# A change to a kernel

A Trainium2 kernel in raw Bass. Each change is traced through the code before it is run; then its result is given, and at the end why.

## The inputs

From the reference program:

~~~python
D_MODEL = 1024
BATCH = 1
SEQ = 512
DEPTH = 2
HEAD_DIM = 128
N_Q_HEADS = D_MODEL // HEAD_DIM
N_KV_HEADS = N_Q_HEADS // 4
W_ATT = N_Q_HEADS * HEAD_DIM
W_KV = N_KV_HEADS * HEAD_DIM
W_SC = D_MODEL
SC_WIDTH = 3
W_CF = D_MODEL
CF_WIDTH = 31
GRID_W = 64
Q_BLOCK = 128
ROPE_THETA = 10000.0
RMS_EPS = 1e-6
LN_EPS = 1e-5
SPLITS = (W_SC, W_SC, W_SC, W_SC,
          W_ATT, W_KV, W_KV, W_ATT,
          W_CF, W_CF, W_CF,
          D_MODEL, D_MODEL, D_MODEL)
P_IN = sum(SPLITS)
kernel_name = "hybrid_conv_gqa_conformer_encoder"
_drawn_inputs = setup_inputs
def setup_inputs(seed: int = 0) -> dict:
    key = jax.random.key(seed)
    ks = jax.random.split(key, 16)
    f32 = jnp.float32
    L, D = DEPTH, D_MODEL
    def nrm(k, shape, scale):
        return jax.random.normal(k, shape, f32) * scale
    return {
        "x": nrm(ks[0], (BATCH, SEQ, D), 1.0),
        "norm_pre": 1.0 + nrm(ks[1], (L, D), 0.05),
        "norm_post": 1.0 + nrm(ks[2], (L, D), 0.05),
        "w_in": nrm(ks[3], (L, D, P_IN), D ** -0.5),
        "conv_a_w": nrm(ks[4], (L, SC_WIDTH, W_SC), SC_WIDTH ** -0.5),
        "q_norm": 1.0 + nrm(ks[5], (L, HEAD_DIM), 0.05),
        "k_norm": 1.0 + nrm(ks[6], (L, HEAD_DIM), 0.05),
        "conv_c_w": nrm(ks[7], (L, CF_WIDTH, W_CF), CF_WIDTH ** -0.5),
        "conv_c_b": nrm(ks[8], (L, W_CF), 0.02),
        "ln_c_g": 1.0 + nrm(ks[9], (L, W_CF), 0.05),
        "ln_c_b": nrm(ks[10], (L, W_CF), 0.02),
        "w_out_a": nrm(ks[11], (L, W_SC, D), W_SC ** -0.5),
        "w_out_b": nrm(ks[12], (L, W_ATT, D), W_ATT ** -0.5),
        "w_out_c": nrm(ks[13], (L, W_CF, D), W_CF ** -0.5),
        "w_o": nrm(ks[14], (L, D, D), D ** -0.5),
    }
def setup_inputs(seed=0):
    import zlib
    import numpy as np
    out = dict(_drawn_inputs(seed))
    spreads = {}
    factors = {'q_norm': 8.0, 'k_norm': 8.0, 'ln_c_b': 4.606}
    for name, (base, spread) in spreads.items():
        noise = np.random.default_rng([zlib.crc32(name.encode()), seed]).standard_normal(out[name].shape)
        drawn = base * np.exp(spread * noise) if base else spread * noise
        out[name] = __import__('jax').numpy.asarray(drawn.astype(out[name].dtype))
    for name, factor in factors.items():
        out[name] = (out[name] * factor).astype(out[name].dtype)
    return out
~~~

## The kernel

This version passes the check below. Parts that the changes do not touch are left out, as marked.

~~~python
from contextlib import ExitStack
import numpy as np
import concourse.bass as bass
from concourse import mybir
from concourse.alu_op_type import AluOpType as ALU
F32 = mybir.dt.float32
F32R = mybir.dt.float32r
ACT = mybir.ActivationFunctionType
AX_X = mybir.AxisListType.X
P = 128
D = 1024
SEQ = 512
DEPTH = 2
KC = D // P
TB = SEQ // P
HEADS = KC
KV_HEADS = 2
GROUP = HEADS // KV_HEADS
TAPS_A, TAPS_C = 3, 31
PAD_A, PAD_C = TAPS_A // 2, TAPS_C // 2
RMS_EPS, LN_EPS = 1e-6, 1e-5
# ... lines 22 to 26 left out
UNIT_TILES = ("q", "a_c", "a_x", "a_b", "a_g", "b_g", "c_v", "c_u")
UT = len(UNIT_TILES)
GROUP_SLABS = 2 + GROUP * UT
GROUP_USES = TB + GROUP * UT
SLAB_A = KV_HEADS * GROUP_SLABS
USE_A = KV_HEADS * GROUP_USES
SLAB_B, USE_B = SLAB_A + 2 * KC, USE_A + 2 * KC
# ... lines 34 to 42 stand in the diff
PC_BIAS = PC_C + (KC + 1) * TAPS_C
PC_A = PC_BIAS + KC + 1
PC_LNG = PC_A + KC * TAPS_A
# ... lines 46 to 55 left out
    for gate, out in (("m_a", "w_out_a"), ("m_b", "w_out_b")):
# ... lines 57 to 64 left out
def encoder_kernel(nc, x, slabs, params, pre_gain, post_gain, ident, rot, cos, sin, residual, out):
    with ExitStack() as ctx:
        def sb(name, shape, dt=F32, where=ctx):
            return where.enter_context(nc.sbuf_tensor(name, shape, dt))
        def sem(name):
            return ctx.enter_context(nc.semaphore(name))
# ... lines 71 to 78 stand in the diff
        xres = cc[:, 1:KC + 1, :].rearrange("p (t a) n -> p t (a n)", t=TB)
        raw = sb("raw", [P, 2, KC, P])
        w_hi, w_lo = sb("w_hi", [P, 2, KC, P], F32R), sb("w_lo", [P, 2, KC, P], F32R)
        with ExitStack() as attention_time:
            k_hi, k_lo = (sb(n, [P, SEQ], F32R, attention_time) for n in ("k_hi", "k_lo"))
# ... lines 84 to 91 stand in the diff
        first_hi, first_lo = (a[:].rearrange("p a (b n) -> p (a b) n", n=P) for a in (pt_hi, pt_lo))
# ... lines 93 to 106 stand in the diff
        ca = sb("ca", [P, 2, SEQ])
        val = sb("val", [P, SEQ])
        bval = sb("bval", [P, SEQ])
# ... lines 110 to 113 left out
        ones = sb("ones", [P, 1])
        ln_eps = sb("ln_eps", [P, 1])
        half_neg = sb("half_neg", [P, TB])
# ... lines 117 to 123 stand in the diff
        const_ld, ident_ld, rot_ld, saved, store = sem("const_ld"), sem("ident_ld"), sem("rot_ld"), sem("saved"), sem("store")
        xr_ld = [sem(f"xr_ld{t}") for t in range(TB)]
        pre_ld, post_ld = sem("pre_ld"), sem("post_ld")
        slab_ld = [sem(f"slab_ld{i}") for i in range(2)]
        hi_ready, lo_ready = sem("hi_ready"), sem("lo_ready")
        mm_done = sem("mm_done")
        taken = [sem(f"taken{i}") for i in range(BANKS)]
        setup = sem("setup")
        rot_ready, par_ld, taps_ready = sem("rot_ready"), sem("par_ld"), sem("taps_ready")
        x_ready, x_sq, x_ms, x_r, xn_ready, x_tr, h_hi_ready, h_lo_ready = (
            sem(n) for n in ("x_ready", "x_sq", "x_ms", "x_r", "xn_ready", "x_tr", "h_hi_ready", "h_lo_ready"))
# ... lines 135 to 140 left out
        pt_tr, pt_hi_ready, pt_lo_ready, pv_done = (sem(n) for n in ("pt_tr", "pt_hi_ready", "pt_lo_ready", "pv_done"))
        b_tanh, b_val, b_hi, b_lo = (sem(n) for n in ("b_tanh", "b_val", "b_hi", "b_lo"))
        a_conv, a_tanh, a_val, a_hi, a_lo = (
            sem(n) for n in ("a_conv", "a_tanh", "a_val", "a_hi", "a_lo"))
        c_step, c_ready, c_summed = sem("c_step"), sem("c_ready"), sem("c_summed")
        m_tanh, m_val, y_ready, y_hi, y_lo = (sem(n) for n in ("m_tanh", "m_val", "y_ready", "y_hi", "y_lo"))
        ln_mean, ln_xc, ln_sq, ln_sum, ln_var, ln_sd, ln_r = (
# ... lines 148 to 154 stand in the diff
            return turns + b // BANKS + 2
# ... lines 156 to 165 stand in the diff
            pool.memset(mean_w[:], 1.0 / D).then_inc(setup, 1)
            pool.memset(half_neg[:], -0.5).then_inc(setup, 1)
            pool.memset(ln_eps[:], LN_EPS).then_inc(setup, 1)
            pool.memset(upad[:], 0.0).then_inc(setup, 1)
            pool.memset(axpad[:], 0.0).then_inc(setup, 1)
            pool.memset(rs[:, 0:1], 0.0).then_inc(lo_ready, 2)
            pool.memset(rs[:, 1:2], 0.0).then_inc(mm_done, 2)
# ... lines 173 to 177 left out
            pool.tensor_copy(rot_r[:], rot_f).then_inc(rot_ready, 1)
            def lo(base, s, hi_part=None, to=None):
                if to is None:
                    hi_part, to = w_hi[:, s % 2], w_lo[:, s % 2]
                pool.wait_ge(hi_ready, base + s + 1)
                pool.tensor_tensor(to, raw[:, s % 2], hi_part.bitcast(F32), ALU.subtract)\
                    .then_inc(lo_ready, 1)
# ... lines 185 to 197 stand in the diff
                    with pool.Fori(0, GROUP) as i:
# ... lines 199 to 216 stand in the diff
                act.dma_start(xres[:, t, :], x[t * P:(t + 1) * P, :]).then_inc(xr_ld[t], 16)
                if t == 0:
                    act.dma_start(rot_f, rot).then_inc(rot_ld, 16)
                    act.dma_start(gpre[:], pre_gain[0].broadcast_to((P, D))).then_inc(pre_ld, 16)
                    act.dma_start(ident_sb[:], ident).then_inc(ident_ld, 16)
# ... lines 222 to 263 stand in the diff
                        turns = l * LAYER_TURNS + g * (GROUP_USES // BANKS) + i * (UT // BANKS) + 1
                        u = l * HEADS + g * GROUP + i
                        j = g * GROUP + i
                        rope = kg * (GROUP + 1) + i + 1
                        def exps(t):
                            act.wait_ge(s_nb, u * TB + t + 1)
                            act.activation(probs[:, t, :], ps_s[:], ACT.Exp, bias=nb[:, t:t + 1],
                                           scale=srq[:, t:t + 1], accum_out=rs[:, t:t + 1]).then_inc(s_exp, 1)
# ... lines 272 to 292 left out
                        hi(base, 5, use)
                        exps(2)
                        exps(3)
# ... lines 296 to 302 stand in the diff
                        act.wait_ge(a_val, u + 1)
                        act.activation(p1_hi[:, j, :], val[:], ACT.Copy, scale=0.5).then_inc(a_hi, 1)
                        pt_part(2)
                        hi(base, 8, use)
# ... lines 307 to 320 stand in the diff
                        for s in range(2):
                            hi(base, 2 * s + 2, use)
                            act.wait_ge(taken[(2 * s + 3) % BANKS], taken_at(turns, 2 * s - 1))
                            act.activation(gate[:], bank[2 * s][:], ACT.Tanh, scale=0.5).then_inc(taken[2 * s], 1)
                            if squares:
                                act.wait_ge(ln_xc, l * KC + jj * 2 + s + 1)
                                act.wait_ge(ln_sum, l * (KC + 1) + jj * 2 + 1)
                                act.activation(sq[:, s, :], cc[:, jj * 2 + s + 1, :], ACT.Square).then_inc(ln_sq, 1)
                            hi(base, 2 * s + 3, use)
# ... lines 330 to 335 left out
                base = l * LAYER_SLABS + SLAB_G
                use = l * LAYER_USES + USE_G + 2
                for c in range(KC):
# ... lines 339 to 344 left out
                    if c:
                        act.wait_ge(taken[(c - 1) % BANKS], taken_at(l * LAYER_TURNS + USE_G // BANKS, c - 1))
                    act.activation(gate[:], bank[c % BANKS][:], ACT.Tanh, scale=0.5).then_inc(g_t, 1)
                    act.wait_ge(n_v, n + 1)
                    act.activation(p1_hi[:, c, :], bval[:], ACT.Copy, scale=0.25).then_inc(n_hi, 1)
# ... lines 350 to 373 stand in the diff
            pe.wait_ge(ident_ld, 16)
            def product(out, k, hi_a, lo_a, hi_b, lo_b, first, last):
                pe.matmul(out, hi_a, hi_b, start=first, stop=False)
                pe.matmul(out, hi_a, lo_b, start=False, stop=False)
                return pe.matmul(out, lo_a, hi_b, start=False, stop=last)
            def half_tile(slab, s, turns, b, act_hi, act_lo, part, ready=None, slab_hi=None, slab_lo=None):
# ... lines 380 to 387 left out
                for k in range(part * KC // 2, (part + 1) * KC // 2):
                    mm = product(out, k, slab_hi[:, k, :], slab_lo[:, k, :], act_hi[:, k, :], act_lo[:, k, :],
                                 k == 0, k == KC - 1)
                if part == 1:
                    mm.then_inc(mm_done, 1)
# ... lines 393 to 423 stand in the diff
                        pe.matmul(ps_t[:], rot_r[:], g_hi[:], start=True, stop=False)
                        pe.matmul(ps_t[:], rot_r[:], g_lo[:], start=False, stop=True).then_inc(rot_done, 1)
                    def unit(i, first):
                        base = l * LAYER_SLABS + g * GROUP_SLABS + i * UT + 2
                        turns = l * LAYER_TURNS + g * (GROUP_USES // BANKS) + i * (UT // BANKS) + 1
# ... lines 429 to 435 stand in the diff
                            ts = slice(t * P, (t + 1) * P)
                            if t == 0:
                                pe.wait_ge(q_ms, u + 1)
                            else:
                                pe.wait_ge(s_exp, u * TB + t)
                            product(ps_s[:], 0, r_hi[:, ts], r_lo[:, ts], k_hi[:], k_lo[:], True, True).then_inc(s_done, 1)
                        def turn(b):
# ... lines 443 to 446 left out
                            for t in range(TB):
                                mm = pe.transpose(ps_t[:, t * P:(t + 1) * P], probs[:, t, b * P:(b + 1) * P], ident_sb[:])
# ... lines 449 to 455 left out
                        if first:
                            pe.wait_ge(k_norm, kg + 1)
                            for t in range(TB):
                                mm = pe.transpose(ps_t[:, t * P:(t + 1) * P], k_raw[:, t, :], ident_sb[:])
                            mm.then_inc(k_tr, 1)
                        part(1, 0)
                        if first:
# ... lines 463 to 475 stand in the diff
                            part(2, 0)
                        part(2, 1)
                        scores(0)
                        part(3, 0)
# ... lines 480 to 496 left out
                        part(7, 0)
                        pv(3)
                        part(7, 1)
# ... lines 500 to 505 stand in the diff
                        turns = l * LAYER_TURNS + use_at // BANKS + jj
                        for s in range(2):
                            tile(base, 2 * s, turns, 2 * s)
                            half_tile(base, 2 * s + 1, turns, 2 * s + 1, in_hi, in_lo, 0, (ready, value - KC // 2))
# ... lines 510 to 515 left out
                pe.matmul(ps_s[:], mean_w[:], c_sum, start=True, stop=True).then_inc(ln_var, 1)
                with pe.Fori(0, 2) as jj:
                    for c in range(KC // 2):
                        tile(l * LAYER_SLABS + SLAB_G + jj * 4, c, l * LAYER_TURNS + USE_G // BANKS + jj, c)
# ... lines 520 to 537 stand in the diff
            for t in range(TB):
                dve.wait_ge(xr_ld[t], 16)
                dve.memset(ri[:, t:t + 1], 0.0).then_inc(x_ready, 1)
# ... lines 541 to 543 left out
            def conv_c(n, chunk, turns):
                first = n * TAPS_C
# ... lines 546 to 550 left out
                for m in range(TAPS_C):
# ... lines 552 to 560 left out
                    else:
                        to = (ps_c if m % 2 == 0 else acc1)[:]
                        dve.wait_ge(c_step, first + m - 1)
                        dve.scalar_tensor_tensor(to, source, w, to, ALU.mult, ALU.add).then_inc(c_step, 1)
                    yield
                dve.wait_ge(c_step, first + TAPS_C)
# ... lines 567 to 604 stand in the diff
                    for t in range(TB):
                        k_scaled = dve.tensor_scalar(k_raw[:, t, :], k_raw[:, t, :], rk[:, t:t + 1], None, ALU.mult)
# ... lines 607 to 623 left out
                    def unit(i, first):
# ... lines 625 to 721 left out
                        dve.wait_ge(taken[2], taken_at(turns, 6))
                        dve.wait_ge(mm_done, use + 8)
                        dve.scalar_tensor_tensor(upad[:, PAD_C:PAD_C + SEQ], gate[:], 1.0, bank[3][:], ALU.add, ALU.mult)\
                            .then_inc(taken[3], 1)
# ... lines 726 to 731 stand in the diff
                        turns = l * LAYER_TURNS + use_at // BANKS + jj
                        for s in range(2):
                            j = jj * 2 + s
                            if n == 1:
                                dve.tensor_tensor(cc[:, j + 1, :], cc[:, j + 1, :], ps_o[:], ALU.subtract).then_inc(ln_xc, 1)
                            dve.wait_ge(taken[2 * s], taken_at(turns, 2 * s))
                            dve.wait_ge(mm_done, use + 2 * s + 2)
                            to = y[:, j, :] if n == 0 else bval[:]
# ... lines 740 to 776 left out
                for c in range(KC):
# ... lines 778 to 784 left out
                    dve.scalar_tensor_tensor(val[:], gate[:], 1.0, bank[c % BANKS][:], ALU.add, ALU.mult)\
                        .then_inc(taken[c % BANKS], 1)
                    dve.wait_ge(n_s, n + 1)
                    dve.wait_ge(taken[c % BANKS], taken_at(l * LAYER_TURNS + USE_G // BANKS, c))
                    dve.tensor_tensor(bval[:], val[:], ca[:, 0, :], ALU.mult).then_inc(n_v, 1)
                    dve.wait_ge(n_hi, n + 1)
# ... lines 791 to 815 stand in the diff
    tokens = np.arange(SEQ)
    pos = np.stack([tokens // GRID_W, tokens % GRID_W]).astype(np.float32)
    angle = (inv_freq[None, :, None] * pos[:, None, :]).astype(np.float32)
# ... lines 819 to 829 left out
def kernel(**inputs):
    import concourse.bacc as bacc
    from concourse.bass_utils import run_bass_kernel_spmd
    a = {k: np.asarray(v) for k, v in inputs.items()}
# ... lines 834 to 841 stand in the diff
    by_chunk = lambda v: v.reshape(DEPTH, -1, KC, P).transpose(0, 3, 2, 1)
    params[:DEPTH, :, PC_C + TAPS_C:PC_BIAS] = by_chunk(a["conv_c_w"]).reshape(DEPTH, P, -1)
    params[:DEPTH, :, PC_BIAS + 1:PC_A] = by_chunk(a["conv_c_b"])[..., 0]
# ... lines 845 to 857 left out
    residual = nc.dram_tensor("residual", (SEQ, D), F32).ap()
# ... lines 859 to 862 left out
~~~

## The check

Each version is built for the chip and then run in the instruction-level simulator with its race detector on. The run must end, and the outputs must be finite and agree with the reference within bounds. A version can fail by a data race, a semaphore race, a deadlock, NaN or inf, wrong values, a read of memory that it has not written, or a refusal by the build. The simulator fills memory that was never written with NaN and refuses most reads of bytes that still belong to an earlier tile.

## Change 1, to the kernel above

~~~diff
--- before.py
+++ after.py
@@ -34,9 +34,10 @@
 SLAB_G, USE_G = SLAB_B + 2 * KC, USE_B + 2 * KC
 SLAB_C, USE_C = SLAB_G + KC, USE_G + KC
 SLAB_O, USE_O = SLAB_C + 2 * KC, USE_C + 2 * KC
-QUARTERS = 4
+HALVES = 2
 LAYER_SLABS = SLAB_O + KC
-LAYER_USES = USE_O + QUARTERS * TB
+O_ORDER = ((0, 0), (1, 0), (0, 1), (1, 1), (2, 0), (2, 1), (3, 0), (3, 1))
+LAYER_USES = USE_O + len(O_ORDER)
 BANKS = 4
 LAYER_TURNS = LAYER_USES // BANKS
 PC_C = 0
@@ -71,8 +72,7 @@
         h_hi, h_lo = sb("h_hi", [P, KC, SEQ], F32R), sb("h_lo", [P, KC, SEQ], F32R)
         with ExitStack() as p1_time:
             p1_hi, p1_lo = (sb(n, [P, KC, SEQ], F32R, p1_time) for n in ("p1_hi", "p1_lo"))
-        alt_hi, alt_lo = sb("alt_hi", [P, 2, KC, P], F32R), sb("alt_lo", [P, 2, KC, P], F32R)
-        sb("p1_rest", [P, KC, SEQ])
+        alt_hi, alt_lo = sb("alt_hi", [P, 4, KC, P], F32R), sb("alt_lo", [P, 4, KC, P], F32R)
         p2_hi, p2_lo = sb("p2_hi", [P, KC, SEQ], F32R), sb("p2_lo", [P, KC, SEQ], F32R)
         cc = sb("cc", [P, KC + 1, SEQ])
         c_sum = cc[:, 0, :]
@@ -84,8 +84,10 @@
             v_hi, v_lo = (sb(n, [P, TB, P], F32R, attention_time) for n in ("v_hi", "v_lo"))
             probs = sb("probs", [P, TB, SEQ], F32, attention_time)
             pt_hi, pt_lo = (sb(n, [P, 2, SEQ], F32R, attention_time) for n in ("pt_hi", "pt_lo"))
-            g_hi, g_lo = (sb(n, [P, SEQ], F32R, attention_time) for n in ("g_hi", "g_lo"))
-            r_hi, r_lo = (sb(n, [P, SEQ], F32R, attention_time) for n in ("r_hi", "r_lo"))
+            with ExitStack() as rotation_time:
+                g_hi, g_lo = (sb(n, [P, SEQ], F32R, rotation_time) for n in ("g_hi", "g_lo"))
+                r_hi, r_lo = (sb(n, [P, SEQ], F32R, rotation_time) for n in ("r_hi", "r_lo"))
+            last_hi, last_lo = (sb(n, [P, KC, P], F32R, attention_time) for n in ("last_hi", "last_lo"))
             rope1, rope2 = (sb(n, [P, SEQ], F32, attention_time) for n in ("rope1", "rope2"))
         k_raw = probs[:, 0, :].rearrange("p (t n) -> p t n", t=TB)
         k_junk = probs[:, 1, 0:P]
@@ -93,14 +95,19 @@
         with ExitStack() as y_time:
             y = sb("y", [P, KC, SEQ], F32, y_time)
             sq = sb("sq", [P, 2, SEQ], F32, y_time)
-        xn = sb("xn", [P, 2, D])
-        junk = sb("junk", [P, 2 * D])
-        yo = sb("yo", [P, TB, D])
-        rot_f = sb("attention_rest", [P, 2 * SEQ])[:, 0:P]
+            o_hi, o_lo = (sb(n, [P, 2, KC, P], F32R, y_time) for n in ("o_hi", "o_lo"))
+        xn0 = sb("xn0", [P, D])
+        yo = sb("yo", [P, 2, D])
+        xn1 = sb("xn1", [P, D])
+        xn = (xn0, xn1)
+        junk = sb("junk", [P, D])
+        sb("attention_rest", [P, 4 * D])
+        gpost = sb("gpost", [P, D])
+        rot_f = gpost[:, 0:P]
         cos_sb, sin_sb = sb("cos_sb", [P, SEQ]), sb("sin_sb", [P, SEQ])
         upad = sb("upad", [P, SEQ + 2 * PAD_C])
         axpad = sb("axpad", [P, SEQ + 2 * PAD_A])
-        gpre, gpost = sb("gpre", [P, D]), sb("gpost", [P, D])
+        gpre = sb("gpre", [P, D])
         acc1 = sb("acc1", [P, SEQ])
         gate = sb("gate", [P, SEQ])
         ac_sb = sb("ac_sb", [P, SEQ])
@@ -117,7 +124,8 @@
         ss_x, ms_x, rx = (sb(n, [P, TB]) for n in ("ss_x", "ms_x", "rx"))
         ss_k, ms_k, rk = (sb(n, [P, TB]) for n in ("ss_k", "ms_k", "rk"))
         ms_q, rq, srq = (sb(n, [P, TB]) for n in ("ms_q", "rq", "srq"))
-        ss_o, so, ms_o, ro = sb("ss_o", [P, TB, QUARTERS]), sb("so", [P, TB]), sb("ms_o", [P, TB]), sb("ro", [P, TB])
+        ss_o = sb("ss_o", [P, TB, HALVES])
+        half_ms, ms_o, ro = (sb(n, [P, TB]) for n in ("half_ms", "ms_o", "ro"))
         mx, nb, rs, ri = (sb(n, [P, TB]) for n in ("mx", "nb", "rs", "ri"))
         bank = [ctx.enter_context(nc.psum_tensor(f"bank{i}", [P, SEQ], F32)) for i in range(BANKS)]
         ps_s, ps_t, ps_o, ps_c = (ctx.enter_context(nc.psum_tensor(n, [P, SEQ], F32)) for n in ("ps_s", "ps_t", "ps_o", "ps_c"))
@@ -148,7 +156,7 @@
             sem(n) for n in ("ln_mean", "ln_xc", "ln_sq", "ln_sum", "ln_var", "ln_sd", "ln_r"))
         n_z, n_n, n_t, n_s, g_t, n_v, n_hi, n_lo = (
             sem(n) for n in ("n_z", "n_n", "n_t", "n_s", "g_t", "n_v", "n_hi", "n_lo"))
-        o_sq, o_ss, o_ms, o_r, o_scaled = (sem(n) for n in ("o_sq", "o_ss", "o_ms", "o_r", "o_scaled"))
+        o_sq, o_half, o_ms, o_r, o_scaled = (sem(n) for n in ("o_sq", "o_half", "o_ms", "o_r", "o_scaled"))
         def free_at(turns, b):
             return turns + b // BANKS + 1
         def taken_at(turns, b):
@@ -156,10 +164,14 @@
         block = ctx.enter_context(nc.Block())
         @block.sync
         def _(sp):
-            with sp.Fori(0, DEPTH * LAYER_SLABS // 2) as n2:
+            with sp.Fori(0, DEPTH * LAYER_SLABS // 2 + 1) as n2:
                 for s in range(2):
                     sp.wait_ge(lo_ready, n2 * 2 + s + 1)
                     sp.dma_start(raw[:, s, :, :], slabs[n2, s]).then_inc(slab_ld[s], 16)
+            for t in range(TB):
+                sp.wait_ge(x_ready, DEPTH * TB + t + 1)
+                sp.dma_start(out[t * P:(t + 1) * P, :], xres[:, t, :]).then_inc(store, 16)
+            sp.wait_ge(store, TB * 16)
         @block.gpsimd
         def _(pool):
             pool.memset(ones[:], 1.0).then_inc(setup, 1)
@@ -185,13 +197,17 @@
             def power(ready, value, out, ms, done):
                 pool.wait_ge(ready, value)
                 pool.tensor_tensor(out, ms, half_neg[:, 0:out.shape[1]], ALU.pow).then_inc(done, 1)
+            def x_power(n, t):
+                power(x_ms, n * TB + t + 1, rx[:, t:t + 1], ms_x[:, t:t + 1], x_r)
+            def first_slabs(base):
+                lo(base, 0)
+                lo(base, 1)
+            for t in range(3):
+                x_power(0, t)
+            first_slabs(0)
             with pool.Fori(0, DEPTH) as l:
-                for t in range(TB):
-                    if t == 2:
-                        for s in range(2):
-                            lo(l * LAYER_SLABS, s)
-                    power(x_ms, l * TB + t + 1, rx[:, t:t + 1], ms_x[:, t:t + 1], x_r)
-                with pool.Fori(0, KV_HEADS) as g:
+                x_power(l, 3)
+                def group(g):
                     lo(l * LAYER_SLABS + g * GROUP_SLABS + 2, 0, first_hi, first_lo)
                     lo(l * LAYER_SLABS + g * GROUP_SLABS + 2, 1)
                     power(k_ms, l * KV_HEADS + g + 1, rk[:], ms_k[:], k_r)
@@ -199,18 +215,34 @@
                         base = l * LAYER_SLABS + g * GROUP_SLABS + i * UT + 2
                         u = l * HEADS + g * GROUP + i
                         for s in range(2, UT + 2):
-                            lo(base, s)
+                            own = (last_hi[:], last_lo[:]) if s == UT - 1 else ()
+                            lo(base, s, *own)
                             if s == 2:
                                 power(q_ms, u + 1, rq[:], ms_q[:], q_r)
-                with pool.Fori(0, (SLAB_O - SLAB_A) // 2) as j:
+                group(0)
+                with pool.Fori(1, KV_HEADS) as g:
+                    group(g)
+                with pool.Fori(0, (SLAB_O - SLAB_A) // 2 - 1) as j:
                     for s in range(2):
                         lo(l * LAYER_SLABS + SLAB_A + 2 + j * 2, s)
-                for q in range(1, QUARTERS):
-                    for s in range(2):
-                        hl = (None, None) if q % 2 == 0 else (alt_hi[:, s], alt_lo[:, s])
-                        lo(l * LAYER_SLABS + SLAB_O + 2 * q, s, *hl)
-                for t in range(TB):
+                o_base = l * LAYER_SLABS + SLAB_O
+                for s in range(KC):
+                    if s // 2 == 0:
+                        lo(o_base, s, o_hi[:, s], o_lo[:, s])
+                    elif s // 2 == 1:
+                        lo(o_base, s)
+                    else:
+                        lo(o_base, s, alt_hi[:, s - 4], alt_lo[:, s - 4])
+                def o_power(t):
                     power(o_ms, l * TB + t + 1, ro[:, t:t + 1], ms_o[:, t:t + 1], o_r)
+                o_power(0)
+                o_power(1)
+                x_power(l + 1, 0)
+                x_power(l + 1, 1)
+                o_power(2)
+                x_power(l + 1, 2)
+                first_slabs((l + 1) * LAYER_SLABS)
+                o_power(3)
         @block.scalar
         def _(act):
             for t in range(TB):
@@ -222,42 +254,54 @@
             act.dma_start(cos_sb[:], cos).then_inc(const_ld, 16)
             act.dma_start(sin_sb[:], sin).then_inc(const_ld, 16)
             act.dma_start(par[:], params[0]).then_inc(par_ld, 16)
+            def split(base, s, to=None):
+                act.wait_ge(slab_ld[s % 2], base * 8 + (s // 2 + 1) * 16)
+                act.activation(w_hi[:, s % 2] if to is None else to, raw[:, s % 2], ACT.Copy).then_inc(hi_ready, 1)
             def hi(base, s, use, to=None):
-                act.wait_ge(slab_ld[s % 2], base * 8 + (s // 2 + 1) * 16)
                 act.wait_ge(mm_done, use + (s - 1))
-                act.activation(w_hi[:, s % 2] if to is None else to, raw[:, s % 2], ACT.Copy).then_inc(hi_ready, 1)
-            with act.Fori(0, DEPTH) as l:
-                for t in range(TB):
-                    if t == 2:
-                        for s in range(2):
-                            hi(l * LAYER_SLABS, s, l * LAYER_USES + 2)
-                    act.wait_ge(x_ready, l * TB + t + 1)
-                    if t:
-                        act.wait_ge(x_sq, l * TB + t)
-                    act.activation(junk[:, 0:D], xres[:, t, :], ACT.Square, accum_out=ss_x[:, t:t + 1]).then_inc(x_sq, 1)
-                act.dma_start(residual.rearrange("(t p) n -> p t n", p=P), xres).then_inc(saved, 16)
-                act.wait_ge(par_ld, l * 16 + 16)
-                for n in range(2 * TB):
-                    t, half = n // 2, n % 2
-                    bank_t = (ps_t if half == 0 else ps_s)[:].rearrange("p (c n) -> p c n", c=KC // 2)
-                    act.wait_ge(x_tr, l * 2 * TB + n + 1)
+                split(base, s, to)
+            def x_squares(n, t):
+                act.wait_ge(x_ready, n * TB + t + 1)
+                act.activation(junk[:], xres[:, t, :], ACT.Square, accum_out=ss_x[:, t:t + 1]).then_inc(x_sq, 1)
+            def h_parts(n, t):
+                for half in range(2):
+                    bank_t = (ps_t, ps_s)[half][:].rearrange("p (c n) -> p c n", c=KC // 2)
+                    act.wait_ge(x_tr, n * 2 * TB + 2 * t + half + 1)
                     act.activation(h_hi[:, half * 4:half * 4 + 4, t * P:(t + 1) * P], bank_t, ACT.Copy)\
                         .then_inc(h_hi_ready, 1)
-                with act.Fori(0, KV_HEADS) as g:
+            x_squares(0, 0)
+            split(0, 0)
+            act.wait_ge(x_sq, 1)
+            x_squares(0, 1)
+            split(0, 1)
+            h_parts(0, 0)
+            act.wait_ge(x_sq, 2)
+            x_squares(0, 2)
+            h_parts(0, 1)
+            with act.Fori(0, DEPTH) as l:
+                def group(g, first_group):
                     base = l * LAYER_SLABS + g * GROUP_SLABS
                     use = l * LAYER_USES + g * GROUP_USES + 2
                     kg = l * KV_HEADS + g
                     for t in range(TB):
+                        if first_group and t == 0:
+                            act.wait_ge(x_sq, l * TB + 3)
+                            x_squares(l, 3)
+                            act.dma_start(residual.rearrange("(t p) n -> p t n", p=P), xres).then_inc(saved, 16)
                         act.wait_ge(mm_done, use + t + 1)
-                        if t == 0:
-                            hi(base + 2, 0, use + 1, first_hi)
-                        if t == TB - 1:
-                            hi(base + 2, 1, use + TB)
                         if t:
                             act.wait_ge(k_sq, kg * TB + t)
                         act.activation(k_junk, bank[t][:, 0:P], ACT.Square, accum_out=ss_k[:, t:t + 1])\
                             .then_inc(k_sq, 1)
                         act.activation(v_hi[:, t, :], bank[t][:, P:2 * P], ACT.Copy).then_inc(v_hi_ready, 1)
+                        if first_group and t < 2:
+                            h_parts(l, 2 + t)
+                        if t == 1:
+                            split(base + 2, 0, first_hi)
+                        if t == TB - 1:
+                            split(base + 2, 1)
+                    if first_group:
+                        act.wait_ge(par_ld, l * 16 + 16)
                     def unit(i, first):
                         base = l * LAYER_SLABS + g * GROUP_SLABS + i * UT + 2
                         use = l * LAYER_USES + g * GROUP_USES + i * UT + TB + 2
@@ -296,7 +340,7 @@
                         hi(base, 6, use)
                         act.activation(gate[:], bank[0][:], ACT.Tanh, scale=0.5).then_inc(a_tanh, 1)
                         pt_part(0)
-                        hi(base, 7, use)
+                        hi(base, 7, use, last_hi[:])
                         pt_part(1)
                         act.wait_ge(taken[0], taken_at(turns, 4))
                         act.activation(gate[:], bank[1][:], ACT.Tanh, scale=0.5).then_inc(b_tanh, 1)
@@ -307,14 +351,17 @@
                         act.wait_ge(taken[1], taken_at(turns, 5))
                         act.activation(gate[:], bank[2][:], ACT.Tanh, scale=0.5).then_inc(taken[2], 1)
                         pt_part(3)
-                        hi(base, 9, use)
+                        hi(base, 9, use - 1)
                         act.wait_ge(b_val, u + 1)
                         act.activation(p2_hi[:, j, :], bval[:], ACT.Copy, scale=0.5).then_inc(b_hi, 1)
                     unit(0, True)
                     with act.Fori(1, GROUP) as i:
                         unit(i, False)
-                def gates(stage_slab, stage_use, squares=False):
-                    with act.Fori(0, KC // 2) as jj:
+                group(0, True)
+                with act.Fori(1, KV_HEADS) as g:
+                    group(g, False)
+                def gates(stage_slab, stage_use, squares=False, pairs=KC // 2):
+                    with act.Fori(0, pairs) as jj:
                         base = l * LAYER_SLABS + stage_slab + jj * 4
                         use = l * LAYER_USES + stage_use + jj * 4 + 2
                         turns = l * LAYER_TURNS + stage_use // BANKS + jj
@@ -350,24 +397,55 @@
                 for t in range(TB):
                     act.dma_start(xres[:, t, :], residual[t * P:(t + 1) * P, :]).then_inc(xr_ld[t], 16)
                 act.dma_start(par[:], params[l + 1]).then_inc(par_ld, 16)
-                gates(SLAB_C, USE_C)
+                gates(SLAB_C, USE_C, pairs=KC // 2 - 1)
                 base = l * LAYER_SLABS + SLAB_O
                 use = l * LAYER_USES + USE_O + 2
-                for q in range(QUARTERS):
-                    if q + 1 < QUARTERS:
-                        for s in range(2):
-                            hi(base + 2 * q + 2, s, use + q * TB + 1 - s, alt_hi[:, s] if q % 2 == 0 else None)
-                    for t in range(TB):
-                        act.wait_ge(mm_done, use + q * TB + t + 1)
-                        if q or t:
-                            act.wait_ge(o_sq, (l * QUARTERS + q) * TB + t)
-                        act.activation(junk[:, 0:2 * P], bank[t][:, 0:2 * P], ACT.Square,
-                                       accum_out=ss_o[:, t, q:q + 1]).then_inc(o_sq, 1)
-                act.wait_ge(o_sq, (l + 1) * QUARTERS * TB)
-            for t in range(TB):
-                act.wait_ge(x_ready, DEPTH * TB + t + 1)
-                act.dma_start(out[t * P:(t + 1) * P, :], xres[:, t, :]).then_inc(store, 16)
-            act.wait_ge(store, TB * 16)
+                turns = l * LAYER_TURNS + USE_O // BANKS - 1
+                for s in range(2):
+                    if s == 0:
+                        hi(base - 4, 2, use - 4)
+                    else:
+                        split(base, 0, o_hi[:, 0])
+                        act.wait_ge(mm_done, use - 1)
+                    act.wait_ge(taken[(2 * s + 3) % BANKS], taken_at(turns, 2 * s - 1))
+                    act.activation(gate[:], bank[2 * s][:], ACT.Tanh, scale=0.5).then_inc(taken[2 * s], 1)
+                    if s == 0:
+                        hi(base - 4, 3, use - 4)
+                split(base, 1, o_hi[:, 1])
+                hi(base, 2, use - 2)
+                hi(base, 3, use - 2)
+                def o_squares(n, x_before):
+                    t, half = O_ORDER[n]
+                    act.wait_ge(mm_done, use + n + 1)
+                    act.wait_ge(x_sq, l * TB + x_before)
+                    if n:
+                        act.wait_ge(o_sq, l * len(O_ORDER) + n)
+                    act.activation(junk[:, 0:SEQ], bank[(2 * t + half) % BANKS][:], ACT.Square,
+                                   accum_out=ss_o[:, t, half:half + 1]).then_inc(o_sq, 1)
+                def next_squares(t, o_before):
+                    act.wait_ge(o_sq, l * len(O_ORDER) + o_before)
+                    act.wait_ge(x_sq, (l + 1) * TB + t)
+                    x_squares(l + 1, t)
+                split(base, 4, alt_hi[:, 0])
+                split(base, 5, alt_hi[:, 1])
+                o_squares(0, TB)
+                split(base, 6, alt_hi[:, 2])
+                o_squares(1, TB)
+                split(base, 7, alt_hi[:, 3])
+                o_squares(2, TB)
+                o_squares(3, TB)
+                next_squares(0, 4)
+                next_squares(1, 4)
+                o_squares(4, TB + 2)
+                h_parts(l + 1, 0)
+                o_squares(5, TB + 2)
+                h_parts(l + 1, 1)
+                next_squares(2, 6)
+                o_squares(6, TB + 3)
+                split((l + 1) * LAYER_SLABS, 0)
+                split((l + 1) * LAYER_SLABS, 1)
+                o_squares(7, TB + 3)
+                act.wait_ge(o_sq, (l + 1) * len(O_ORDER))
         @block.tensor
         def _(pe):
             pe.wait_ge(setup, 6)
@@ -393,31 +471,35 @@
             def tile(slab, s, turns, b, act_hi=h_hi, act_lo=h_lo):
                 half_tile(slab, s, turns, b, act_hi, act_lo, 0)
                 half_tile(slab, s, turns, b, act_hi, act_lo, 1)
-            with pe.Fori(0, DEPTH) as l:
-                for n in range(2 * TB):
-                    t, half = n // 2, n % 2
-                    to = ps_t if half == 0 else ps_s
-                    if half == 0:
-                        pe.wait_ge(xn_ready, l * TB + t + 1)
-                    if n >= 2:
-                        pe.wait_ge(h_lo_ready, l * 2 * TB + n - 1)
+            def turn_x(n, t):
+                pe.wait_ge(xn_ready, n * TB + t + 1)
+                for half in range(2):
+                    to = (ps_t, ps_s)[half]
+                    if t:
+                        pe.wait_ge(h_lo_ready, n * 2 * TB + 2 * t + half - 1)
                     for c in range(4):
-                        mm = pe.transpose(to[:, c * P:(c + 1) * P], xn[:, t % 2, (half * 4 + c) * P:(half * 4 + c + 1) * P],
+                        mm = pe.transpose(to[:, c * P:(c + 1) * P], xn[t % 2][:, (half * 4 + c) * P:(half * 4 + c + 1) * P],
                                           ident_sb[:])
                     mm.then_inc(x_tr, 1)
-                with pe.Fori(0, KV_HEADS) as g:
-                    pe.wait_ge(h_lo_ready, l * 2 * TB + 2 * TB)
+            turn_x(0, 0)
+            turn_x(0, 1)
+            with pe.Fori(0, DEPTH) as l:
+                def group(g, first_group):
                     kg = l * KV_HEADS + g
                     base = l * LAYER_SLABS + g * GROUP_SLABS
                     turns = l * LAYER_TURNS + g * (GROUP_USES // BANKS)
                     pe.wait_ge(lo_ready, base + 1 + 3)
                     for t in range(TB):
+                        if first_group:
+                            pe.wait_ge(h_lo_ready, l * 2 * TB + 2 * (t + 1))
                         pe.wait_ge(taken[t], free_at(turns, t))
                         ts = slice(t * P, (t + 1) * P)
                         for k in range(KC):
                             mm = product(bank[t][:, 0:2 * P], k, h_hi[:, k, ts], h_lo[:, k, ts], w_hi[:, :, k, :],
                                          w_lo[:, :, k, :], k == 0, k == KC - 1)
                         mm.then_inc(mm_done, 1)
+                        if first_group and t < 2:
+                            turn_x(l, 2 + t)
                     def rotate(n):
                         pe.wait_ge(rot_ready, 1)
                         pe.wait_ge(g_lo_ready, n)
@@ -429,7 +511,7 @@
                         u = l * HEADS + g * GROUP + i
                         rope = kg * (GROUP + 1) + i + 1
                         def part(s, n):
-                            own = (first_hi, first_lo) if first and s == 0 else (None, None)
+                            own = (first_hi, first_lo) if first and s == 0 else (last_hi, last_lo) if s == UT - 1 else (None, None)
                             half_tile(base, s, turns, s, h_hi, h_lo, n, None, *own)
                         def scores(t):
                             pe.wait_ge(r_lo_ready, rope + 1)
@@ -463,13 +545,12 @@
                             pe.wait_ge(rope1_ready, kg + 1)
                             rotate(rope)
                             part(1, 1)
+                            part(2, 0)
                         pe.wait_ge(q_sq, u + 1)
                         for t in range(TB):
                             mm = pe.matmul(ps_s[:, t:t + 1], val[:, t * P:(t + 1) * P], ones[:], start=True, stop=True)
                         mm.then_inc(q_ss, 1)
-                        if first:
-                            part(2, 0)
-                        else:
+                        if not first:
                             part(1, 1)
                         rotate(rope + 1)
                         if not first:
@@ -500,6 +581,9 @@
                     unit(0, True)
                     with pe.Fori(1, GROUP) as i:
                         unit(i, False)
+                group(0, True)
+                with pe.Fori(1, KV_HEADS) as g:
+                    group(g, False)
                 def projection(slab_at, use_at, ready, value, in_hi, in_lo):
                     with pe.Fori(0, KC // 2) as jj:
                         base = l * LAYER_SLABS + slab_at + jj * 4
@@ -520,18 +604,36 @@
                 projection(SLAB_C, USE_C, n_lo, l * KC + KC, p1_hi, p1_lo)
                 base = l * LAYER_SLABS + SLAB_O
                 turns = l * LAYER_TURNS + USE_O // BANKS
-                for q in range(QUARTERS):
-                    o_hi, o_lo = (w_hi, w_lo) if q % 2 == 0 else (alt_hi, alt_lo)
-                    pe.wait_ge(lo_ready, base + 2 * q + 1 + 3)
-                    for t in range(TB):
-                        pe.wait_ge(taken[t], free_at(turns, q * TB + t))
-                        ts = slice(t * P, (t + 1) * P)
-                        for k in range(KC):
-                            if q == 0 and t == 0:
-                                pe.wait_ge(y_lo, l * KC + k + 1)
-                            mm = product(bank[t][:, 0:2 * P], k, p2_hi[:, k, ts], p2_lo[:, k, ts], o_hi[:, :, k, :],
-                                         o_lo[:, :, k, :], k == 0, k == KC - 1)
+                o_pairs = ((o_hi, o_lo), (w_hi, w_lo), (alt_hi[:, 0:2], alt_lo[:, 0:2]), (alt_hi[:, 2:4], alt_lo[:, 2:4]))
+                def o_product(t, pair, chunks=range(KC), first_time=False):
+                    b = 2 * t + pair // 2
+                    to = bank[b % BANKS][:, pair % 2 * 2 * P:(pair % 2 + 1) * 2 * P]
+                    ts = slice(t * P, (t + 1) * P)
+                    pair_hi, pair_lo = o_pairs[pair]
+                    if chunks[0] == 0:
+                        pe.wait_ge(lo_ready, base + 2 * pair + 1 + 3)
+                        if pair % 2 == 0:
+                            pe.wait_ge(taken[b % BANKS], free_at(turns, b))
+                    for k in chunks:
+                        if first_time:
+                            pe.wait_ge(y_lo, l * KC + k + 1)
+                        mm = product(to, k, p2_hi[:, k, ts], p2_lo[:, k, ts], pair_hi[:, :, k, :], pair_lo[:, :, k, :],
+                                     k == 0, k == KC - 1)
+                    if pair % 2 == 1:
                         mm.then_inc(mm_done, 1)
+                o_product(0, 0, range(KC - 1), True)
+                o_product(1, 0, range(KC - 1))
+                o_product(0, 0, range(KC - 1, KC), True)
+                o_product(1, 0, range(KC - 1, KC))
+                for pair in range(1, 4):
+                    o_product(0, pair)
+                    o_product(1, pair)
+                for t in (2, 3):
+                    for half in range(HALVES):
+                        o_product(t, 2 * half)
+                        o_product(t, 2 * half + 1)
+                        if t == 2:
+                            turn_x(l + 1, half)
         @block.vector
         def _(dve):
             dve.wait_ge(setup, 6)
@@ -567,38 +669,44 @@
                 dve.tensor_tensor(cc[:, chunk, :], ps_c[:], acc1[:], ALU.add).then_inc(c_ready, 1)
                 dve.wait_ge(c_ready, n + 2)
                 dve.tensor_tensor(c_sum, c_sum, cc[:, chunk, :], ALU.add).then_inc(c_summed, 1)
-            with dve.Fori(0, DEPTH) as l:
-                def normed(t):
-                    dve.wait_ge(x_sq, l * TB + t + 1)
-                    dve.tensor_scalar(ms_x[:, t:t + 1], ss_x[:, t:t + 1], 1.0 / D, RMS_EPS, ALU.mult, ALU.add).then_inc(x_ms, 1)
-                    if t == 0:
-                        dve.wait_ge(pre_ld, l * 16 + 16)
-                    dve.wait_ge(x_r, l * TB + t + 1)
-                    if t >= 2:
-                        dve.wait_ge(x_tr, l * 2 * TB + 2 * (t - 1))
-                    dve.scalar_tensor_tensor(xn[:, t % 2, :], xres[:, t, :], rx[:, t:t + 1], gpre[:], ALU.mult, ALU.mult)\
-                        .then_inc(xn_ready, 1)
-                normed(0)
-                normed(1)
-                for n in range(2 * TB):
-                    t, half = n // 2, n % 2
-                    bank_t = (ps_t if half == 0 else ps_s)[:].rearrange("p (c n) -> p c n", c=KC // 2)
-                    dve.wait_ge(h_hi_ready, l * 2 * TB + n + 1)
+            def normed(n, t):
+                dve.wait_ge(x_sq, n * TB + t + 1)
+                dve.tensor_scalar(ms_x[:, t:t + 1], ss_x[:, t:t + 1], 1.0 / D, RMS_EPS, ALU.mult, ALU.add).then_inc(x_ms, 1)
+                if t == 0:
+                    dve.wait_ge(pre_ld, n * 16 + 16)
+                dve.wait_ge(x_r, n * TB + t + 1)
+                if t >= 2:
+                    dve.wait_ge(x_tr, n * 2 * TB + 2 * (t - 1))
+                dve.scalar_tensor_tensor(xn[t % 2][:], xres[:, t, :], rx[:, t:t + 1], gpre[:], ALU.mult, ALU.mult)\
+                    .then_inc(xn_ready, 1)
+            def h_rests(n, t):
+                for half in range(2):
+                    bank_t = (ps_t, ps_s)[half][:].rearrange("p (c n) -> p c n", c=KC // 2)
+                    dve.wait_ge(h_hi_ready, n * 2 * TB + 2 * t + half + 1)
                     dve.tensor_tensor(h_lo[:, half * 4:half * 4 + 4, t * P:(t + 1) * P], bank_t,
                                       h_hi[:, half * 4:half * 4 + 4, t * P:(t + 1) * P].bitcast(F32), ALU.subtract)\
                         .then_inc(h_lo_ready, 1)
-                    if half == 1 and t + 2 < TB:
-                        normed(t + 2)
-                with dve.Fori(0, KV_HEADS) as g:
-                    dve.wait_ge(const_ld, 2 * 16)
-                    dve.wait_ge(saved, l * 16 + 16)
+            normed(0, 0)
+            normed(0, 1)
+            h_rests(0, 0)
+            normed(0, 2)
+            h_rests(0, 1)
+            with dve.Fori(0, DEPTH) as l:
+                def group(g, first_group):
                     kg = l * KV_HEADS + g
                     for t in range(TB):
+                        if first_group and t == 0:
+                            normed(l, 3)
                         dve.wait_ge(v_hi_ready, kg * TB + t + 1)
                         dve.wait_ge(k_sq, kg * TB + t + 1)
                         dve.tensor_copy(k_raw[:, t, :], bank[t][:, 0:P]).then_inc(k_copied, 1)
                         dve.tensor_tensor(v_lo[:, t, :], bank[t][:, P:2 * P], v_hi[:, t, :].bitcast(F32), ALU.subtract)\
                             .then_inc(taken[t], 1)
+                        if first_group and t < 2:
+                            h_rests(l, 2 + t)
+                    if first_group:
+                        dve.wait_ge(const_ld, 2 * 16)
+                        dve.wait_ge(saved, l * 16 + 16)
                     dve.tensor_scalar(ms_k[:], ss_k[:], 1.0 / P, RMS_EPS, ALU.mult, ALU.add).then_inc(k_ms, 1)
                     dve.wait_ge(k_r, kg + 1)
                     dve.wait_ge(k_copied, kg * TB + TB)
@@ -726,6 +834,9 @@
                     unit(0, True)
                     with dve.Fori(1, GROUP) as i:
                         unit(i, False)
+                group(0, True)
+                with dve.Fori(1, KV_HEADS) as g:
+                    group(g, False)
                 def merged(use_at, n, conv=None):
                     def two_chunks(jj):
                         use = l * LAYER_USES + use_at + jj * 4 + 2
@@ -791,25 +902,42 @@
                     dve.wait_ge(n_v, n + 1)
                     minus(p1_lo[:, c, :], bval[:], 0.25, p1_hi[:, c, :], n_lo)
                 merged(USE_C, 2)
-                for q in range(QUARTERS):
-                    for t in range(TB):
-                        dve.wait_ge(o_sq, (l * QUARTERS + q) * TB + t + 1)
-                        dve.tensor_copy(yo[:, t, q * 2 * P:(q + 1) * 2 * P], bank[t][:, 0:2 * P])\
-                            .then_inc(taken[t], 1)
-                        if q == QUARTERS - 1:
-                            n = l * TB + t + 1
-                            dve.tensor_reduce(so[:, t:t + 1], ss_o[:, t, :], AX_X, ALU.add).then_inc(o_ss, 1)
-                            dve.wait_ge(o_ss, n)
-                            dve.tensor_scalar(ms_o[:, t:t + 1], so[:, t:t + 1], 1.0 / D, RMS_EPS, ALU.mult, ALU.add).then_inc(o_ms, 1)
-                            if t == 0:
-                                dve.wait_ge(post_ld, l * 16 + 16)
-                            dve.wait_ge(xr_ld[t], l * 16 + 32)
-                            dve.wait_ge(o_r, n)
-                            dve.wait_ge(taken[t], taken_at(l * LAYER_TURNS + USE_O // BANKS, q * TB + t))
-                            dve.scalar_tensor_tensor(yo[:, t, :], yo[:, t, :], ro[:, t:t + 1], gpost[:], ALU.mult, ALU.mult)\
-                                .then_inc(o_scaled, 1)
-                            dve.wait_ge(o_scaled, n)
-                            dve.tensor_tensor(xres[:, t, :], xres[:, t, :], yo[:, t, :], ALU.add).then_inc(x_ready, 1)
+                def half_square(t):
+                    dve.wait_ge(o_sq, l * len(O_ORDER) + O_ORDER.index((t, 0)) + 1)
+                    dve.tensor_scalar(half_ms[:, t:t + 1], ss_o[:, t, 0:1], 1.0 / D, RMS_EPS, ALU.mult, ALU.add)\
+                        .then_inc(o_half, 1)
+                def finished(t):
+                    n = l * TB + t + 1
+                    dve.wait_ge(o_sq, l * len(O_ORDER) + O_ORDER.index((t, 1)) + 1)
+                    dve.wait_ge(o_half, n)
+                    dve.tensor_scalar(ms_o[:, t:t + 1], ss_o[:, t, 1:2], 1.0 / D, half_ms[:, t:t + 1], ALU.mult, ALU.add)\
+                        .then_inc(o_ms, 1)
+                    if t == 0:
+                        dve.wait_ge(post_ld, l * 16 + 16)
+                    dve.wait_ge(xr_ld[t], l * 16 + 32)
+                    dve.wait_ge(o_r, n)
+                    for half in range(HALVES):
+                        b = 2 * t + half
+                        cols = slice(half * SEQ, (half + 1) * SEQ)
+                        dve.scalar_tensor_tensor(yo[:, t % 2, cols], bank[b % BANKS][:], ro[:, t:t + 1], gpost[:, cols],
+                                                 ALU.mult, ALU.mult).then_inc(taken[b % BANKS], 1)
+                    for half in range(HALVES):
+                        b = 2 * t + half
+                        dve.wait_ge(taken[b % BANKS], taken_at(l * LAYER_TURNS + USE_O // BANKS, b))
+                    dve.tensor_tensor(xres[:, t, :], xres[:, t, :], yo[:, t % 2, :], ALU.add).then_inc(x_ready, 1)
+                half_square(0)
+                half_square(1)
+                finished(0)
+                finished(1)
+                normed(l + 1, 0)
+                normed(l + 1, 1)
+                half_square(2)
+                h_rests(l + 1, 0)
+                finished(2)
+                h_rests(l + 1, 1)
+                normed(l + 1, 2)
+                half_square(3)
+                finished(3)
 def rope_tables():
     n_freq = P // 4
     inv_freq = (np.float32(THETA) ** (-np.arange(n_freq, dtype=np.float32) / np.float32(n_freq))).astype(np.float32)
@@ -834,8 +962,8 @@
     f32 = np.float32
     blocks = {n: a[n].reshape(DEPTH, KC, P, -1, P) for n in ("w_in", "w_out_a", "w_out_b", "w_out_c", "w_o")}
     order = slab_order()
-    slabs = np.empty((DEPTH * LAYER_SLABS // 2, 2, P, KC, P), f32)
-    flat = slabs.reshape(DEPTH, LAYER_SLABS, P, KC, P)
+    slabs = np.zeros((DEPTH * LAYER_SLABS // 2 + 1, 2, P, KC, P), f32)
+    flat = slabs[:-1].reshape(DEPTH, LAYER_SLABS, P, KC, P)
     for n, (name, b) in enumerate(order):
         flat[:, n] = blocks[name][:, :, :, b, :].transpose(0, 2, 1, 3)
     params = np.zeros((DEPTH + 1, P, PC_N), f32)
~~~

### Trace

**1. Diff inventory.**
- Constants: O becomes 8 uses (`O_ORDER`), so LAYER_USES = 136, LAYER_TURNS = 34, LAYER_SLABS = 132.
- `alt_hi`/`alt_lo` grow to 4 slabs and replace `p1_rest`.
- `last_hi`/`last_lo` overlay g and r. `o_hi`/`o_lo`, `xn0`, `yo`, `xn1` and `junk` are laid out anew, and `rot_f` moves into `gpost`.
- `ss_o`, `half_ms` and `o_half` are new or reshaped.
- SP: one extra slab pair, and the output stores.
- Pool, ACT, PE, DVE: group 0 is peeled, O is reordered, and the next layer's norm moves into this layer's tail.
- PE: `part(2, 0)` precedes the q sums in the first unit. ACT: the `par_ld` wait moves. Host: `slabs` gains a zero pair.

**2. Space and aliases.** Attention in KiB: k 0-4, v 4-8, probs 8-16, pt_hi 16-20, pt_lo 20-24, g 24-28, r 28-32, rope 32-36. `last_hi` covers 24-28 and `last_lo` 28-32. In y time: y 0-16, sq 16-20, o_hi 20-28, o_lo 28-36. Then xn0 0-4, yo 4-12, xn1 12-16, junk 16-20, rest 20-36, which is 36 as before. Alt takes 16+16, exactly p1's 32. `ss_o` loses as much as the other small tensors gain. The total does not grow.

**3. Slab stream.** A layer has 132 slabs. Pool counts 2 + 64 + 2 + 64 (groups, with the next two slabs fetched by each unit 3), then 27 pairs from slab 70 to 123, then 8 for O from 124, then `first_slabs` at 132. ACT's C stage now ends at C+13. The tail takes `hi(base - 4, 2)` and 3, which are C+14 and C+15, then O 0 to 7. The orders agree. The last pair is slabs 264 and 265: `slab_ld` needs 264*8+16 = 2128 = 133*16, and SP makes 133 trips. SP's last wait is 266 = 2 + 264 subtractions, so it is met. The host shape has 133 pairs.

**4. Is `last_hi` written while g is read, or `last_lo` while r is read?** `hi(base, 7, use, last_hi[:])` follows `exps(3)` on ACT, whose `s_nb` follows all four score products. Those needed `r_lo_ready`, hence the rotation. Pool writes `last_lo` only after `hi_ready`. The previous unit's slab 7 use is below use+6. In the next unit of the same group, g comes from tile 0, which PE computes after part(7, 1); MATMULs complete in program order. Both directions hold.

**5. `hi(base, 9, use - 1)`.** It waits for use+7, so tiles 0 to 6 are done. Slot 1 last held slab 5, because slab 7 sits in `last_hi`. The weaker wait is enough.

**6. O slabs.** With use = 130, `hi(base, 2, use - 2)` waits 129: C tile 14 is done, slot 0 free. `hi(base, 3, ...)` waits 130: C tile 15 is done. The alt splits follow, so p1's last reads are over. `o_hi` overlays pt_lo and `last_hi`, long read by then. The next layer's slab 0 split follows `o_squares(6)`, which waits for mm_done use+7. That is (3,0), the last reader of `w_hi`.

**7. O products.** mm_done order: pair 1 gives (0,0), (1,0); pair 3 gives (0,1), (1,1); then (2,0), (2,1), (3,0), (3,1). This equals `O_ORDER`. Do groups clash in a bank? Pair 0 is interrupted at chunk 7 only by bank 2's group, and each pair closes before its neighbour's start. By the Trainium skill's PSUM page, a start clears bits and not data, so the finished half survives. Banks: b = 0..7 gives two turns each, and `finished` increments each bank once per b. Turn 32 plus 2 makes 34.

**8. Tail across engines.** DVE `finished(0)` needs o_sq 3, which ACT supplies before `next_squares(0, 4)`. `normed(l+1, 0)` needs x_sq and `x_power(l+1, 0)`, which stands after o_power 0 and 1. PE's `turn_x(l+1, 0)` follows (2,0), and ACT's `h_parts(l+1, 0)` follows `o_squares(4)`. DVE runs `h_rests(0)` before `finished(2)`, so `turn_x(l+1, 1)` gets h_lo_ready n*8+1 and +2. `finished(2)` uses o_power(2), after x_power(1). Then x_squares 2, `normed(2)`, o_squares(6), the two splits, `first_slabs`, o_squares(7) and o_power(3) follow. No cycle appears.

**9. Next layer's start.** PE tile 0 needs h_lo_ready 2 and tile 1 needs 4; both exist from the tail. `turn_x(l, 2)` runs after tile 0, and tile 2 waits 6. `h_rests(l, 2)` stands after DVE's tile 0. `normed(l, 3)` waits x_tr l*8+4. The prologue gives the same state for l = 0. PE's tile 3 wait of 8 frees ps_t and ps_s for k.

**10. Does `k_junk` (10-10.5) or `v_hi` (4-6) overwrite `yo` while `finished(3)` reads it?** ACT first runs `x_squares(l, 3)`, which waits x_ready l*4+4, incremented by that very add. `k_raw` follows `v_hi_ready`. `xn0` under k_hi is read by turn 2 before k is rotated. `xn1` lies under probs rows 2 and 3, first written by exps. `first_hi` on `junk`: the split stands after `h_parts(l, 3)`, whose x_tr depends on x_sq 4. Each overlap is fenced.

**11. Junk and sums.** `o_squares` waits x_sq and the previous o_sq; `next_squares` waits o_sq and x_sq. `half_ms` = s0/D + eps, then s1/D is added through a [P,1] fp32 scalar after `o_half` n. That is the same mean, and `o_half` makes the same-engine read safe, which the VectorE page of the Trainium skill demands. `taken_at` guards the yo reads.

**12. xres, residual, stores.** The residual DMA is issued after x_ready l*4+4. DVE waits `saved` before anything in a unit can write cc. SP waits x_ready 9 to 12, and the total is 4+8. Nothing writes xres afterwards; the extra norm only reads it. `normed(2, 0)` wants pre_ld 48. The loop's gain load is left out, but the preamble loads layer 0 alone, so a load per layer is implied; its padding is unseen.

**13. `rot_f` in `gpost`.** The post gain load is left out. The printed ACT prelude does not contain it, and the attention products depend on `rot_ready`. The printed lines show no conflict.

**14. The `par_ld` wait.** Formerly it preceded h_hi and reached DVE through that. Now it precedes unit(0) on ACT. DVE's first parameter reads, and any own wait, are left out; ACT's later k and q results would carry it. This stays open, with no visible fault.

**15. `part(2, 0)` before the q sums.** It needs hi and lo of slab 2. Pool does `lo(base, 2)` before the q power. ACT's position of hi 2 is left out, so a cycle is neither shown nor excluded.

**16. Weighing.** No printed line yields a fault. The riskiest new access is `k_junk` and `v_hi` over `yo`, closed by `act.wait_ge(x_ready, n * TB + t + 1)` in `x_squares(l, 3)`. Remaining risk sits in the unseen lines of steps 13 to 15. The forecast is that the version passes.

Verdict before the run: it passes the check (chance of passing: 77 in 100).

### Result

The version failed with a semaphore race.

~~~text
SemaphoreRace: The program ends on core 0 but no engine of the core is ordered after these semaphore increments. Wait for each on core 0 before the program ends (a plain Pool drain also waits for Pool's own DMAs):
  semaphore $122 par_ld: Activation (I-1292) (incremented it to 48)
~~~

## Trying a fix

The message names the load into `par` issued on Activation that raises `par_ld` to 48. `params[0]` gives 16, and `params[l + 1]` gives 32 at l = 0 and 48 at l = 1. The printed wait, `act.wait_ge(par_ld, l * 16 + 16)`, asks only for 16 and 32; nothing printed waits for 48. Before the change, ACT issued the output stores behind this load and ended with a wait for 64 on `store`, which likely ordered the end after the load. The change moved stores and wait to SP, so that order is gone. A repair must supply a wait for `DEPTH * 16 + 16` = 48 before the end. It belongs after ACT's layer loop, on the issuing engine. The last `xr_ld` and `pre_ld` counts have DVE waits, the last `slab_ld` counts ACT waits.

~~~diff
--- before.py
+++ after.py
@@ -447,4 +447,5 @@
                 o_squares(7, TB + 3)
                 act.wait_ge(o_sq, (l + 1) * len(O_ORDER))
+            act.wait_ge(par_ld, DEPTH * 16 + 16)
         @block.tensor
         def _(pe):
~~~

ACT now ends only once `par_ld` reaches 48, the full total of three loads of 16, so the named increment precedes the end. The load was issued earlier on ACT and waits for nothing behind this line, so no cycle arises. No space or other count changes. The message lists a single increment at the program's end, so the run got through its body; a wrong value or another fault hidden until now is the remaining risk, and a small one. Chance of passing: 88 in 100.

The patched version passed the check.

The run confirms that ordering ACT's end after the third `par` load removes the race and uncovers no second fault; it was not run on a chip. The wait cures the fault: it asks for the full count, and as it stands after ACT's layer loop it undoes no part of the change. The try is stricter than the message where it says that a repair must supply a wait and that it belongs on the issuing engine: a wait on another engine of the core, or another ordering, would also do. The load that raises `pre_ld` to 48 is left out, but DVE's wait for that count was met, since the run ended.

## Why change 1 failed

The message states the rule: before the program ends, some engine of the core must be ordered after every such increment. The named increment shows that this holds even for a load that serves no layer. No printed line waited for 48 before the change either, so that version's order hung on some other wait; that this was ACT's closing wait on `store` is inferred.

Harm on a chip is not shown here: the load is issued before the C and O stages of the last layer, and it fills `par` for a layer that never runs.

The trace in hindsight. Step 12 checked the data of the moved stores and the count "4+8", but never asked what else ACT's removed `act.wait_ge(store, TB * 16)` had ordered. Step 14 looked at `par_ld` only for first reads, left it open "with no visible fault" and never totalled the semaphore. The printed `params = np.zeros((DEPTH + 1, P, PC_N), f32)` shows that one load serves no layer. Step 12 did this kind of count for `pre_ld`. Step 16 is therefore false where it says that no printed line yields a fault and places the remaining risk in the unseen lines: the loads, the printed wait and the removed closing wait were all in view.

Step 3 miscounts: a group is 2 + 4 * 8 = 34 slabs, so two groups make 68, not 2 + 64 + 2 + 64. With the next two slabs that is 70, so its later figures stand. Step 2 is also wrong that the small tensors balance: `ss_o` loses 8 floats per partition and `half_ms` merely replaces `so`, so they shrink by 8. Step 10 is loose about `v_hi`: at 4-6 KiB it lies under slot 0 of `yo`, which `finished(2)` reads, while `finished(3)` reads slot 1 at 8-12 KiB; the same `x_ready` wait covers both. None of these slips affects the verdict.

To carry over. When a change moves or removes a wait that may have ordered the program's end, total each DMA semaphore over all trips and check that some engine of the core still waits, or is otherwise ordered, after every increment, above all for a prefetch that nothing reads.
